# A change to a kernel

A Trainium2 kernel in raw Bass. Each change is traced through the code before it is run; then its result is given, and at the end why.

## The inputs

From the reference program:

~~~python
D_MODEL = 1024
BATCH = 1
SEQ = 512
DEPTH = 2
CHUNK = 64
D_MIX = D_MODEL
A_WIDTH = D_MIX // 4
A_HEADS = 4
A_HEAD_DIM = A_WIDTH // A_HEADS
A_BLOCK = 128
POOL_WINDOWS = (2, 4, 8, 16)
B_WIDTH = D_MIX // 4
B_GROUP_DIM = B_WIDTH // len(POOL_WINDOWS)
C_WIDTH = D_MIX - A_WIDTH - B_WIDTH
C_HEADS = 8
C_HEAD_DIM = C_WIDTH // C_HEADS
ROPE_BASE = 10000.0
IN_COLS = 2 * A_WIDTH + B_WIDTH + 4 * C_WIDTH
D_FF = ((8 * D_MODEL // 3 + 127) // 128) * 128
CONV_WIDTH = 3
EPS = 1e-6
DEPTH_2 = 1
D_RNN = D_MODEL // 2
RNN_BLOCKS = 8
RNN_BLOCK = D_RNN // RNN_BLOCKS
CONV_WIDTH_2 = 4
LRU_C = 8.0
N_HEADS = 8
HEAD_DIM = 64
N_KV = 2
REP = N_HEADS // N_KV
D_ATT = N_HEADS * HEAD_DIM
CMP_LEN = 32
CMP_STRIDE = 16
CMP_HIDDEN = 256
SLC_BLOCK = 64
SLC_TOPK = 16
WINDOW = 512
Q_BLOCK = 64
D_FF_2 = 4 * D_MODEL
NEG = -1e30
FORCED = 1e4
_drawn_inputs = setup_inputs
def setup_inputs(seed=0):
    out = dict(first_inputs(seed))
    for name, value in second_inputs(seed + 1).items():
        if name != "x":
            out[name + "_2"] = value
    return out
def setup_inputs(seed=0):
    import zlib
    import numpy as np
    out = dict(_drawn_inputs(seed))
    spreads = {}
    factors = {'a_vnorm_g': 5.748, 'lru_ba_2': 56.751, 'lru_bx_2': 25.725, 'cmp_pos_k_2': 8.0}
    for name, (base, spread) in spreads.items():
        noise = np.random.default_rng([zlib.crc32(name.encode()), seed]).standard_normal(out[name].shape)
        drawn = base * np.exp(spread * noise) if base else spread * noise
        out[name] = __import__('jax').numpy.asarray(drawn.astype(out[name].dtype))
    for name, factor in factors.items():
        out[name] = (out[name] * factor).astype(out[name].dtype)
    return out
~~~

## The kernel

This version passes the check below. Parts that the changes do not touch are left out, as marked.

~~~python
import numpy as np
import concourse.bass as bass
from concourse import mybir
from contextlib import ExitStack
F32 = mybir.dt.float32
F32R = mybir.dt.float32r
ALU = mybir.AluOpType
ACT = mybir.ActivationFunctionType
AX = mybir.AxisListType
P = 128
S = 512
D = 1024
KT = D // P
LAYERS = 2
NT = S // P
DFF = 2816
GRP = 2 * P
NG = DFF // GRP
# ... lines 19 to 24 left out
SLABW = 2048
RING = 3
ADA_SLABS = 24
# ... lines 28 to 33 left out
CMP0 = Q0 + 2
WO2 = CMP0 + 4
FF0 = WO2 + 4
SLABS = FF0 + 2 * NG2
# ... lines 38 to 46 left out
PC_RCONV = PC_POSTMLP + 8
# ... lines 48 to 53 left out
PC_N = PC_POS + 32
N_CMP = 31
CMPC = 34
KKW = 16 * CMPC + 16
# ... lines 58 to 66 left out
C1_KEEP = 2 * P
# ... lines 68 to 102 left out
    for first in range(2):
# ... lines 104 to 118 left out
def build(nc, weights, ada, params, xin, wsT, bsb_in, bw_in, cst1, cst2, gatew, w2k, w2v_in, lruw, yout):
    ctx = ExitStack()
    with ctx:
# ... lines 122 to 130 left out
        def sem(name):
            return ctx.enter_context(nc.semaphore(name))
        x = keep("x", [P, KT, S])
        xh = keep("xh", [P, KT, S], F32R)
        xl = keep("xl", [P, KT, S], F32R)
        wh = keep("wh", [P, RING, SLABW], F32R)
        raw_at = top[0]
        raw = keep("raw", [P, RING, SLABW])
        wl = at("wl", [P, RING, SLABW], F32R, raw_at)
        prm = keep("prm", [P, PC_N])
        keep1 = keep("keep1", [P, C1_KEEP])
        mod = keep("mod", [P, 48])
        silu_c = keep("silu_c", [P, KT])
        eps = keep("eps", [P, 1])
        std = keep("std", [P, S])
# ... lines 146 to 220 left out
        qc = keep("qc", [P, 2, S])
        gg = keep("gg", [P, 4, S])
        cx = keep("cx", [P, 4, S])
        big = top[0]
        rr = at("rr", [P, 4, S], F32, big)
        ii = at("ii", [P, 4, S], F32, big + 8192)
        mm = at("mm", [P, 4, S], F32, big + 16384)
        kkh = at("kkh", [P, 2, 2, KKW], F32R, big + 24576)
        kkl = at("kkl", [P, 2, 2, KKW], F32R, big + 24576 + size([P, 2, 2, KKW]))
# ... lines 230 to 234 left out
        adab_tail = at("adab_tail", [P, ADA_SLABS - LAYERS * NG, KT, GRP], F32, big)
# ... lines 236 to 241 left out
        ab2 = at("ab2", [P, 2, S], F32, ff_at + 28672)
        assert ff_at + 32768 <= big
        ps = ctx.enter_context(nc.psum_tensor("ps", [P, 8, S], F32))
        def bank(b):
# ... lines 246 to 255 stand in the diff
        silu_c_ready = sem("silu_c_ready")
        lru_exp = sem("lru_exp")
        lru_step = sem("lru_step")
        sq_ready, sq_used = sem("sq_ready"), sem("sq_used")
# ... lines 260 to 284 left out
        ada_loaded, ada_done, ada_evac = sem("ada_loaded"), sem("ada_done"), sem("ada_evac")
# ... lines 286 to 289 left out
        zeroed = sem("zeroed")
        gwh_ready, gw_split = sem("gwh_ready"), sem("gw_split")
        proj2_evac = sem("proj2_evac")
        dup_ready, kkh_ready, kk_split = sem("dup_ready"), sem("kkh_ready"), sem("kk_split")
        gate_ready, gates_sig, gates_ready = sem("gate_ready"), sem("gates_sig"), sem("gates_ready")
        hbias_ready, hid_ready = sem("hbias_ready"), sem("hid_ready")
# ... lines 296 to 299 left out
        decay_ready, aa_ready, uu_ready, scan_ready, rnn_ready = (sem("decay_ready"), sem("aa_ready"), sem("uu_ready"),
                                                              sem("scan_ready"), sem("rnn_ready"))
# ... lines 302 to 305 left out
        sq4_ready, sq4_used, std4_ready, rstd4_ready = sem("sq4_ready"), sem("sq4_used"), sem("std4_ready"), sem("rstd4_ready")
        nt4_ready, nh4_ready, nl4_ready = sem("nt4_ready"), sem("nh4_ready"), sem("nl4_ready")
# ... lines 308 to 316 left out
        vector_counts = (ada_evac, gv_ready, ada_summed, up_scaled, conv_done, ffn_added, sc_done, a_ready, act_split, y2_added, act2_split, ab_ready)
        def past(eng, s, n):
            eng.wait_ge(s, n + 1)
        def col(i, n=1):
            return prm[:, i:i + n] if isinstance(i, int) else prm[:, bass.ds(i, n)]
# ... lines 322 to 335 left out
        def _(sp):
            def load(n, s):
                sp.wait_ge(slab_used, n + 1)
                sp.dma_start(raw[:, s, :], cols_dram(n)).then_inc(raw_loaded[s], 16)
# ... lines 340 to 348 left out
            with sp.Fori(1, SLABS // RING) as i:
                for s in range(RING):
                    load(i * RING + s, s)
            for n in range(SLABS // RING * RING, SLABS):
# ... lines 353 to 356 left out
            sp.wait_ge(stored, 16 * KT)
        @block.gpsimd
        def _(pool):
            pool.memset(kpad[:, :, :, :], 0.0).then_inc(kpad_zero, 1)
# ... lines 361 to 367 stand in the diff
                low(n, n % RING)
        @block.tensor
        def _(pe):
            pe.sem_inc(slab_used, RING)
            for s in tensor_counts:
                pe.sem_inc(s, 1)
# ... lines 374 to 377 left out
            def slab_fm(n, s, b0, fresh=None, half=None, kts=tuple(range(KT)), start=True, stop=True):
# ... lines 379 to 382 left out
                for m, i in order:
# ... lines 384 to 387 left out
                    last = product(bank(b0 + m), wh[:, s, w], wl[:, s, w], xh[:, kt, :], xl[:, kt, :],
# ... lines 389 to 393 left out
            def slab_tm(n, s, b0):
                pe.wait_ge(slab_split, n + 1)
                for i in range(NT):
                    out = ps[:, b0 + i // 2, (i % 2) * GRP:(i % 2 + 1) * GRP]
                    tok = slice(i * P, (i + 1) * P)
                    for kt in range(KT):
                        w = slice(kt * GRP, (kt + 1) * GRP)
                        last = product(out, xh[:, kt, tok], xl[:, kt, tok], wh[:, s, w], wl[:, s, w], kt == 0, kt == KT - 1)
# ... lines 402 to 406 left out
            def sum_added(nk, th, buf):
                pe.wait_ge(sq_added, th * (KT - 2) + (KT - 2))
                pe.matmul(bank(7), ones, std[:, :], start=True, stop=False)
                pe.wait_ge(sq_ready, nk * KT + KT)
                pe.matmul(bank(7), ones, buf[:, 1, :], start=False, stop=True).then_inc(sum_done, 1)
            def ada_part(a):
                past(pe, ada_summed, a + 1)
                past(pe, ada_evac, a)
                for m in range(2):
# ... lines 416 to 422 stand in the diff
                    if c in fm_slabs:
                        pe.wait_ge(fm_evac, l * len(fm_slabs) + fm_slabs.index(c) + 1)
                    else:
                        pe.wait_ge(tm_evac, l * len(tm_slabs) + tm_slabs.index(c) + 1)
                for c in range(W_IN):
# ... lines 428 to 433 left out
                    if c == 0:
                        past(pe, ada_evac, l * NG)
# ... lines 436 to 441 left out
                    if c in (5, 7):
                        src, o = (q, 0) if c == 5 else (k, 4)
# ... lines 444 to 446 left out
                        for i in range(4):
                            if o:
                                pe.wait_ge(rope_part, l * 8 + i + 1)
                            pe.matmul(bank(4 + i), rot, src[:, i, :], start=True, stop=True).then_inc(rot_ready, 1)
# ... lines 451 to 529 left out
                def down(j, par, n, s):
# ... lines 531 to 533 left out
                    for o in range(KT):
                        if o >= 3:
                            past(pe, ffn_added, l * 8 * NG + j * 8 + o - 2)
                        for kt in range(2):
                            w = slice(kt * D + o * P, kt * D + o * P + P)
                            last = product(bank(4 + o % 3), wh[:, s, w], wl[:, s, w], ah[:, par, kt, :], al[:, par, kt, :],
# ... lines 540 to 542 left out
                ada_part(l * NG)
                with pe.Fori(0, (NG - 1) // 2) as it:
                    for v in range(2):
# ... lines 546 to 548 left out
                        down(it * 2 + v, v, n + 2, (MLP0 + 4) % RING)
                        ada_part(l * NG + j)
                down(NG - 1, 0, n0 + (LAYER_SLABS - 1), (LAYER_SLABS - 1) % RING)
            past(pe, ada_evac, LAYERS * NG)
# ... lines 553 to 560 stand in the diff
                if evacs[c]:
                    pe.wait_ge(proj2_evac, evacs[c])
                if c in (5, 6):
                    pe.wait_ge(cx_done, 2 * (c - 4))
                if c == 2:
# ... lines 566 to 577 stand in the diff
                    pe.wait_ge(cx_done, 4)
                    for i in range(4):
                        if c == 5:
                            pe.wait_ge(kk_split, i + 1)
# ... lines 582 to 587 stand in the diff
                for kt in range(KT):
                    last = product(ps[:, 4, i * 24:(i + 1) * 24], xh[:, kt, tok], xl[:, kt, tok], gwh[:, kt, :], gwl[:, kt, :],
                                   kt == 0, kt == KT - 1)
            last.then_inc(gate_ready, 1)
            pe.wait_ge(proj2_evac, 6)
            pe.wait_ge(sig_ready, 8)
            for kv in range(2):
                for part in range(2):
                    n = CMP0 + 2 * kv + part
                    s = n % RING
                    pe.wait_ge(slab_split, n + 1)
                    for a8 in range(8):
                        a = part * 8 + a8
                        mh = kkh[:, kv, :, 2 * a:2 * a + 16 * (CMPC - 1) + 1:16]
                        ml = kkl[:, kv, :, 2 * a:2 * a + 16 * (CMPC - 1) + 1:16]
                        for m in range(2):
                            w = slice(a8 * GRP + m * P, a8 * GRP + m * P + P)
# ... lines 605 to 616 stand in the diff
                                     start=(m == 0 and g == 0), stop=(m == 1 and g == 1))
            last.then_inc(kcv_ready, 1)
            pe.wait_ge(hid_ready, 8)
            for g in range(2):
# ... lines 621 to 625 left out
            pe.wait_ge(std4_ready, 1)
            def attend(r, first):
                def scores(U):
                    g, v = U // 9, U % 9
                    past(pe, sc_done, r * 18 + U - 2 if U >= 3 or not first else 0)
                    if v < 8:
                        i = v % 4
                        w = (i + 1) * P
                        pe.matmul(ps[:, U % 3, 0:w], qc[:, g, i * P:(i + 1) * P], ksw[:, v // 4, 0:w], start=True,
                                  stop=True).then_inc(s2_done, 1)
                    else:
                        for i in range(NT):
                            last = pe.matmul(ps[:, U % 3, i * 32:i * 32 + N_CMP], qc[:, g, i * P:(i + 1) * P], kcT[:, 0:N_CMP],
                                             start=True, stop=True)
                        last.then_inc(s2_done, 1)
                def turn(U):
                    v = U % 9
                    pe.wait_ge(p_ready, r * 18 + U + 1)
                    past(pe, pt_evac, r * 18 + U - 2 if U >= 3 or not first else 0)
# ... lines 645 to 652 left out
                if not first:
# ... lines 654 to 682 left out
            with pe.Fori(1, 4) as r:
# ... lines 684 to 689 left out
            for i in range(4):
                pe.wait_ge(sq4_ready, 4 + i + 1)
                pe.matmul(bank(7), ones, sqb2[:, i % 2, :], start=(i == 0), stop=(i == 3)).then_inc(sq4_used, 1)
# ... lines 693 to 704 left out
            def down2(g, par, n, s):
# ... lines 706 to 708 left out
                for o in range(KT):
                    if o >= 4:
                        past(pe, y2_added, g * 8 + o - 3)
                    for kt in range(2):
                        w = slice(kt * D + o * P, kt * D + o * P + P)
                        last = product(bank(2 + o % 4), wh[:, s, w], wl[:, s, w], ah2[:, par, kt, :], al2[:, par, kt, :],
# ... lines 715 to 717 left out
            with pe.Fori(0, (NG2 - 1) // 3) as it:
# ... lines 719 to 721 left out
                    down2(it * 3 + v, v, n + 1, (FF0 + 2 + 2 * v) % RING)
            down2(NG2 - 1, (NG2 - 1) % 3, SLABS - 1, (SLABS - 1) % RING)
            sum_added(8, 6, sqb2)
        @block.scalar
# ... lines 726 to 733 stand in the diff
            def used(n):
                act.wait_ge(slab_used, n + 1 + RING)
            def ahead(c, base, thirds):
                high(base + c + RING, (c + RING) % RING, thirds + (c + RING) // RING)
            def square(nk, i, buf, src, alone=None, th=None):
# ... lines 739 to 742 left out
                act.activation(buf[:, i % 2, :], src[:, i, :], ACT.Square).then_inc(sq_ready, 1)
            def root(alone=None, th=None):
# ... lines 745 to 748 left out
                act.activation(std[:, :], bank(7), ACT.Sqrt, bias=eps[:, :], scale=1.0 / D).then_inc(std_ready, 1)
            def highs(sk, buf, shift):
                for i in range(KT):
                    act.wait_ge(nt_ready, (sk - 2 * LAYERS) * KT + i + 1)
                    act.activation(xh[:, i, :], buf[:, i % 2, :], ACT.Identity, bias=mod[:, shift + i:shift + i + 1])\
# ... lines 754 to 760 stand in the diff
            act.wait_ge(eps_set, 1)
            high(0, 0, 0)
            for i in range(KT):
# ... lines 764 to 770 stand in the diff
                n0 = l * LAYER_SLABS
                n3 = l * (LAYER_SLABS // RING)
                for i in range(KT):
                    high_x(i, col(l * PC_LN + (PC_L + i)))
                high(n0 + 2, 2, n3)
                root(th=l * 2)
                for c in range(W_IN):
# ... lines 778 to 784 left out
                    if c == 1:
                        act.wait_ge(rt_done, l + 1)
                        act.activation(rtok[:, :], ps[:, 7, 0:NT], ACT.Copy).then_inc(rt_ready, 1)
                        act.wait_ge(rt_ready, l + 1)
                    if c in (1, 2, 7, 8):
                        for i in range(NT):
                            src = ps[:, b0 + i // 2, (i % 2) * GRP:(i % 2 + 1) * GRP]
                            dst = va[:, i, :] if c == 1 else xb[:, i, :] if c == 2 else vr[:, i, (c - 7) * GRP:(c - 6) * GRP]
                            last = act.activation(dst, src, ACT.Gelu_apprx_tanh if c == 1 else ACT.Copy, scale=rtok[:, i:i + 1])
# ... lines 794 to 798 left out
                    if c == 1:
                        act.wait_ge(tm_evac, l * 4 + 1)
                        for i in range(NT):
                            last = act.activation(ya[:, i // 2, (i % 2) * GRP:(i % 2 + 1) * GRP], va[:, i, :], ACT.Square, accum_out=vss[:, 0, i:i + 1])
                        last.then_inc(vss_ready, 1)
                        act.wait_ge(vss_ready, l + 1)
                        act.activation(vss[:, 1, :], vss[:, 0, :], ACT.Sqrt, bias=eps[:, :], scale=1.0 / GRP).then_inc(vstd_ready, 1)
                    ahead(c, n0, n3)
                act.wait_ge(tables_loaded, 16 * 3)
                act.activation(bw_cur[:, :, :].rearrange("p a b -> p (a b)"), cols(bw_f, l * 256, 256), ACT.Copy).then_inc(bw_ready, 1)
                for g in range(4):
                    act.wait_ge(pool_ready, l * 4 + g + 1)
                    h = slice(HD * (g % 2), HD * (g % 2) + HD)
                    act.activation(pooled[h, g // 2, :], ps[h, g, :], ACT.Copy).then_inc(pooled_ready, 1)
                for j in range(2):
                    act.wait_ge(ya_ready, l * 2 + j + 1)
                    act.activation(xh[:, j, :], ya[:, j, :], ACT.Copy).then_inc(mix_hi, 1)
                for j in range(2):
                    act.wait_ge(yb_ready, l * 2 + j + 1)
                    act.activation(xh[:, 2 + j, :], bank(4 + j), ACT.Copy, scale=col(l * PC_LN + (PC_L + 10 + j))).then_inc(mix_hi, 1)
                act.wait_ge(kpad_zero, 1)
                with act.Fori(0, 2) as it:
                    act.wait_ge(rope_done, l * 8 + 8)
                    for p in range(2):
# ... lines 823 to 826 left out
                        act.activation(vcur[:, p, :, :], vr[:, :, bass.ds(it * (2 * P) + p * P, P)], ACT.Copy).then_inc(staged, 1)
                    for p in range(2):
                        for hh in range(2):
                            h = slice(HD * hh, HD * hh + HD)
                            act.wait_ge(pv_done, l * 8 + it * 4 + (2 * p + hh + 4))
                            act.activation(y_f[h, bass.ds(it * (2 * S) + p * S, S)], ps[h, 6 + hh, :], ACT.Copy).then_inc(y_evac, 1)
                for t in range(2):
                    act.wait_ge(gr_ready, l * 4 + t + 1)
                    act.activation(ya[:, t, :], ya[:, t, :], ACT.Sqrt).then_inc(gsd_ready, 1)
                for t in range(2):
                    act.wait_ge(yc_ready, l * 4 + t + 3)
                    act.activation(gsq[:, t, :], y[:, 2 * t + 1, :], ACT.Square).then_inc(gsq_ready, 1)
                for turn, i in enumerate(turn_order):
                    if turn == 2:
                        for t in range(2):
                            act.wait_ge(gr_ready, l * 4 + t + 3)
                            act.activation(gsq[:, t, :], gsq[:, t, :], ACT.Sqrt).then_inc(gsd_ready, 1)
                    act.wait_ge(gm_ready, l * 4 + turn + 1)
                    act.activation(xh[:, 4 + i, :], y[:, i, :], ACT.Copy).then_inc(mix_hi, 1)
# ... lines 846 to 864 left out
                def conv_tap(r, j):
                    c = l * PC_CONVN + j * 16 + (PC_CONV + r * 4)
                    past(act, up_scaled, l * 4 * NG + j * 4 + r + 1)
                    act.activation(cv[:, r, :], upb[:, r, :], ACT.Identity, bias=col(c + 3), scale=col(c + 2)).then_inc(cv_init, 1)
                def mlp_step(j, base, thirds, c, par):
# ... lines 870 to 880 left out
                    for r in range(2):
                        past(act, a_ready, l * 2 * NG + j * 2 + r + 1)
                        act.activation(ah[:, par, r, :], ab[:, r, :], ACT.Copy).then_inc(ah_ready, 1)
                mlp_step(0, n0, n3, MLP0, 0)
                with act.Fori(0, (NG - 1) // 2) as it:
# ... lines 886 to 896 left out
            for dst, src in ((t2[:, :], cst2), (gw[:, :, :], gatew), (w2kp[:, :, :, :], w2k), (w2v[:, :, :], w2v_in),
                             (lru[:, :, :, :], lruw)):
                act.dma_start(dst, src).then_inc(tables2_loaded, 16)
            for t in range(ADA_SLABS - LAYERS * NG):
                act.dma_start(adab_tail[:, t, :, :].rearrange("p k c -> p (k c)"), ada[LAYERS * NG + t, :, :]).then_inc(ada_loaded, 16)
# ... lines 902 to 905 left out
            act.wait_ge(tables2_loaded, 16 * 5)
            act.activation(gwh[:, :, :], gw[:, :, :], ACT.Copy).then_inc(gwh_ready, 1)
            highs(4, nt2, shift=0)
            high(B2 + 2, (B2 + 2) % RING, (B2 + 2) // RING)
# ... lines 910 to 916 stand in the diff
                b0 = 2 * (c % 2)
                for m in range(2):
                    if c == 0:
                        last = act.activation(kcv[:, m, :], bank(b0 + m), ACT.Copy)
                    elif c == 1:
                        last = act.activation(ksw[:, m, :], bank(b0 + m), ACT.Copy)
                    elif c == 2:
                        last = act.activation(vv[:, 2 * m:2 * m + 2, :], ps[:, b0 + m, :].rearrange("p (i d) -> p i d", i=2), ACT.Copy)
                    elif c in (3, 4):
                        i = 2 * (c - 3) + m
                        act.activation(cx[:, i, :], bank(b0 + m), ACT.Identity, bias=col(PC_RCONV + 5 * i + 4),
                                       scale=col(PC_RCONV + 5 * i + 3)).then_inc(cx_init, 1)
                    elif c in (5, 6):
                        last = act.activation(gg[:, 2 * (c - 5) + m, :], bank(b0 + m), ACT.Gelu_apprx_tanh)
                    else:
                        last = act.activation(q2[:, 2 * (c - 7) + m, :], bank(b0 + m), ACT.Copy, scale=-HD ** -0.5)
# ... lines 933 to 938 stand in the diff
                            act.activation(kkh[0:HD, kv, g, 0:S], ps[0:HD, 4 + 2 * kv + g, :], ACT.Copy)
                            act.activation(kkh[HD:P, kv, g, 0:S - 1], ps[HD:P, 4 + 2 * kv + g, 1:S], ACT.Copy)
                            act.activation(kkh[:, kv, g, S:S + 31:2], col(PC_POS + 16 * kv, 16), ACT.Copy).then_inc(kkh_ready, 1)
                if c in (5, 6):
                    for i in range(4):
                        act.wait_ge(lru_ready, 4 * (c - 5) + i + 1)
                        act.activation((rr, ii)[c - 5][:, i, :], bank(4 + i), ACT.Sigmoid, bias=col((PC_BA, PC_BX)[c - 5] + i))\
                           .then_inc(sig_ready, 1)
                if c == 6:
                    act.wait_ge(sig_ready, 8)
                    act.wait_ge(lru_step, 15)
                    for i in range(4):
                        act.activation(mm[:, i, :], rr[:, i, :], ACT.Tanh, scale=lru_c[:, 5, i:i + 1]).then_inc(th_ready, 1)
                    act.wait_ge(th_ready, 4)
                    for i in range(4):
                        act.activation(rr[:, i, :], rr[:, i, :], ACT.Exp, scale=lru_c[:, 4, i:i + 1]).then_inc(decay_ready, 1)
                    for i in range(4):
                        act.activation(mm[:, i, :], mm[:, i, :], ACT.Sqrt, scale=-1.0).then_inc(sqrt_ready, 1)
# ... lines 957 to 976 stand in the diff
                act.wait_ge(hbias_ready, 2 * kv + 2)
                for m in range(2):
                    for g in range(2):
                        act.activation(hid[:, kv, m, g, 0:N_CMP], ps[:, 2 + 4 * kv + m, g * CMPC:g * CMPC + N_CMP],
                                       ACT.Gelu_apprx_tanh, bias=hbias[:, 2 * kv + m:2 * kv + m + 1]).then_inc(hid_ready, 1)
            act.wait_ge(kcv_ready, 1)
            act.activation(kcT[:, 0:N_CMP], ps[:, 4, 0:N_CMP], ACT.Copy).then_inc(kcv_evac, 1)
# ... lines 984 to 990 stand in the diff
                    act.activation(qc[h, g, :], cols(q2_f[h, :], r * S, S), ACT.Copy)
                    act.activation(tsl[:, g, :], alibi, ACT.Copy, scale=cols(slopes, r + 4 * g, 1)).then_inc(staged2, 1)
                def exps(U):
                    past(act, sc_done, r * 18 + U + 1)
                    if U % 9 < 8:
                        w = (U % 9 % 4 + 1) * P
                        act.activation(pb[:, U % 3, 0:w], pb[:, U % 3, 0:w], ACT.Exp, bias=soft[:, 0, U:U + 1], scale=-1.0,
                                       accum_out=soft[:, 1, U:U + 1]).then_inc(exp_done, 1)
                    else:
                        act.activation(pb[:, U % 3, 0:P], pb[:, U % 3, 0:P], ACT.Exp, scale=-1.0).then_inc(exp_done, 1)
                def keep_turned(U):
# ... lines 1002 to 1004 left out
                    if v < 8:
                        i = v % 4
                        act.activation(pt[:, v // 4, 0:i + 1, i * P:(i + 1) * P],
                                       ps[:, 3 + U % 3, 0:(i + 1) * P].rearrange("p (j t) -> p j t", t=P), ACT.Copy)\
                           .then_inc(pt_evac, 1)
                    else:
                        act.activation(ptc[0:N_CMP, :], ps[0:N_CMP, 3 + U % 3, :], ACT.Copy).then_inc(pt_evac, 1)
                past(act, s2_done, r * 18)
                past(act, sc_done, r * 18)
                stage(0)
                for U in range(18):
# ... lines 1016 to 1021 stand in the diff
                        head_out(r - 1, 1)
                    if U == 14:
                        head_out(r, 0)
                keep_turned(16)
                keep_turned(17)
            def head_out(r, g):
                h = slice(HD * g, HD * g + HD)
                act.wait_ge(values_used, r * 6 + 3 * g + 6)
                act.activation(cols(att_f[h, :], r * S, S), ps[h, 6 + g, :], ACT.Copy).then_inc(att_evac, 1)
            attend(0, True)
            with act.Fori(1, 4) as r:
# ... lines 1033 to 1035 left out
            for i in range(4):
                if i >= 2:
                    act.wait_ge(sq4_used, 4 + i - 1)
                act.activation(sqb2[:, i % 2, :], att[:, i, :], ACT.Square).then_inc(sq4_ready, 1)
            act.wait_ge(sq4_used, 8)
            act.wait_ge(rstd4_ready, 1)
            act.activation(std[:, :], bank(7), ACT.Sqrt, bias=eps[:, :], scale=2.0 / D).then_inc(std4_ready, 1)
            for i in range(4):
                act.wait_ge(nt4_ready, 4 + i + 1)
                act.activation(xh[:, 4 + i, :], nt2[:, i % 2, :], ACT.Copy).then_inc(nh4_ready, 1)
            for w in range(4):
                n = WO2 + w
                used(n)
                for m in range(2):
                    act.activation(ymix[:, 2 * w + m, :], bank(2 * (w % 2) + m), ACT.Copy).then_inc(y_ready, 1)
# ... lines 1051 to 1053 left out
                if w < 3:
                    after(n)
# ... lines 1056 to 1061 left out
            after(FF0 - 1)
            def relu_step(g, n, thirds, n_s, par):
# ... lines 1064 to 1068 left out
                for r in range(2):
                    past(act, rl_ready, g * 2 + r + 1)
                    act.activation(ah2[:, par, r, :], rl[:, r, :], ACT.Square).then_inc(ah2_ready, 1)
                if n_s is not None:
                    high(n + RING, n_s, thirds)
            relu_step(0, FF0, (FF0 + RING) // RING, FF0 % RING, 0)
            with act.Fori(0, (NG2 - 1) // 3 - 1) as it:
                for v in range(3):
# ... lines 1077 to 1080 left out
                    high(n + 1 + RING, (c + 1) % RING, it * 2 + (c + 1 + RING) // RING)
            for g in range(NG2 - 3, NG2):
                n = FF0 - 1 + 2 * g
                relu_step(g, n, (n + RING) // RING, n % RING if n + RING < SLABS else None, g % 3)
                used(n + 1)
                after(n + 1)
            for i in range(KT):
                past(act, y2_added, 8 * NG2 - 8 + i + 1)
                square(8, i, sqb2, ymix, th=6)
            root(th=6)
        @block.vector
        def _(dve):
# ... lines 1093 to 1099 stand in the diff
            def lru_op(ins):
                step[0] += 1
                ins.then_inc(lru_step, 1)
                dve.wait_ge(lru_step, step[0])
# ... lines 1104 to 1116 left out
            def add_square(nk, th, i, buf):
                dve.wait_ge(sq_ready, nk * KT + i + 1)
                if i == 1:
                    ins = dve.tensor_tensor(std[:, :], buf[:, 0, :], buf[:, 1, :], ALU.add)
                else:
                    dve.wait_ge(sq_added, th * (KT - 2) + i - 1)
                    ins = dve.tensor_tensor(std[:, :], std[:, :], buf[:, i % 2, :], ALU.add)
                ins.then_inc(sq_added, 1)
            def inverse(nk):
                dve.wait_ge(std_ready, nk + 1)
                dve.reciprocal(rstd[:, :], std[:, :]).then_inc(rstd_ready, 1)
                dve.wait_ge(rstd_ready, nk + 1)
            def low_x(sk, gain):
                for i in range(KT):
                    dve.wait_ge(nh_ready, sk * KT + i + 1)
                    dve.scalar_tensor_tensor(xl[:, i, :], x[:, i, :], gain(i), xh[:, i, :].bitcast(F32), ALU.mult, ALU.subtract)\
                       .then_inc(nl_ready, 1)
            def normalise(nk, sk, buf, gain, shift):
                inverse(nk)
                def low(i):
                    dve.wait_ge(nh_ready, sk * KT + i + 1)
                    dve.scalar_tensor_tensor(xl[:, i, :], buf[:, i % 2, :], mod[:, shift + i:shift + i + 1],
                                             xh[:, i, :].bitcast(F32), ALU.add, ALU.subtract).then_inc(nl_ready, 1)
                for i in range(KT):
# ... lines 1141 to 1143 left out
                    if i >= 1:
                        low(i - 1)
# ... lines 1146 to 1157 left out
            def ada_out(a):
                past(dve, ada_done, a + 1)
                dve.tensor_tensor(cols(mod, a * 2, 2), ps[:, 7, 0:2], col(a * 2 + PC_ADAB, 2), ALU.add).then_inc(ada_evac, 1)
# ... lines 1161 to 1164 left out
            with dve.Fori(0, LAYERS) as l:
# ... lines 1166 to 1199 left out
                for j in range(2):
                    for hh in range(2):
# ... lines 1202 to 1204 left out
                        dve.scalar_tensor_tensor(o, ps[h, 4:8, j * 256 + hh * P:j * 256 + hh * P + P],
                                                 prm[h, bass.ds(l * PC_LN + (PC_L + 8 + j), 1)], b, ALU.mult, ALU.add).then_inc(ya_part, 1)
# ... lines 1207 to 1210 left out
                for j in range(2):
                    dve.wait_ge(mix_hi, l * 8 + j + 1)
                    dve.tensor_tensor(xl[:, j, :], ya[:, j, :], xh[:, j, :].bitcast(F32), ALU.subtract).then_inc(mix_split, 1)
                for j in range(2):
                    dve.wait_ge(mix_hi, l * 8 + j + 3)
                    dve.scalar_tensor_tensor(xl[:, 2 + j, :], bank(4 + j), col(l * PC_LN + (PC_L + 10 + j)),
                                             xh[:, 2 + j, :].bitcast(F32), ALU.mult, ALU.subtract).then_inc(mix_split, 1)
# ... lines 1218 to 1244 left out
                for half in range(2):
# ... lines 1246 to 1259 left out
                    for turn, i, dev in turns:
                        dve.wait_ge(mix_hi, l * 8 + turn + 5)
                        dve.tensor_tensor(xl[:, 4 + i, :], y[:, i, :], xh[:, 4 + i, :].bitcast(F32), ALU.subtract).then_inc(mix_split, 1)
# ... lines 1263 to 1321 left out
                with dve.Fori(0, (NG - 1) // 2) as it:
# ... lines 1323 to 1348 left out
            for i in range(KT):
                dve.scalar_tensor_tensor(x[:, i, :], x[:, i, :], col(PC_FINAL + i), rstd[:, :], ALU.mult, ALU.mult).then_inc(xf_ready, 1)
            past(dve, ada_evac, LAYERS * NG)
            def fold(n, scale, g):
# ... lines 1353 to 1367 stand in the diff
            dve.wait_ge(zeroed, 1)
            for kv in range(2):
                for g in range(2):
                    dve.wait_ge(kkh_ready, 2 * kv + g + 1)
                    b = 4 + 2 * kv + g
                    dve.tensor_tensor(kkl[0:HD, kv, g, 0:S], ps[0:HD, b, :], kkh[0:HD, kv, g, 0:S].bitcast(F32), ALU.subtract)
                    dve.tensor_tensor(kkl[HD:P, kv, g, 0:S - 1], ps[HD:P, b, 1:S], kkh[HD:P, kv, g, 0:S - 1].bitcast(F32), ALU.subtract)
                    dve.tensor_tensor(kkl[:, kv, g, S:S + 31:2], col(PC_POS + 16 * kv, 16), kkh[:, kv, g, S:S + 31:2].bitcast(F32),
                                      ALU.subtract).then_inc(kk_split, 1)
            for c in range(2):
                for tap in (1, 2, 3):
                    for m in range(2):
# ... lines 1380 to 1384 left out
                        dve.scalar_tensor_tensor(cx[:, i, tap:S], ps[:, 2 * ((c + 1) % 2) + m, 0:S - tap],
                                                 col(PC_RCONV + 5 * i + 3 - tap), cx[:, i, tap:S],
# ... lines 1387 to 1389 left out
            for i in range(4):
                dve.tensor_tensor(ii[:, i, :], ii[:, i, :], cx[:, i, :], ALU.mult).then_inc(ix_ready, 1)
            for i in range(4):
                dve.wait_ge(decay_ready, i + 1)
                dve.wait_ge(sqrt_ready, i + 1)
                dve.scalar_tensor_tensor(mm[:, i, :], rr[:, i, :], 1.0, mm[:, i, :], ALU.add, ALU.mult).then_inc(aa_ready, 1)
            for i in range(4):
                dve.wait_ge(aa_ready, i + 1)
                dve.wait_ge(ix_ready, i + 1)
                dve.tensor_tensor(mm[:, i, :], mm[:, i, :], ii[:, i, :], ALU.mult).then_inc(uu_ready, 1)
            for i in range(4):
                dve.wait_ge(uu_ready, i + 1)
                dve.tensor_tensor_scan(cx[:, i, :], rr[:, i, :], mm[:, i, :], 0.0, ALU.mult, ALU.add).then_inc(scan_ready, 1)
            dve.wait_ge(proj2_evac, 5)
            for i in range(4):
                dve.wait_ge(scan_ready, i + 1)
                dve.tensor_tensor(cx[:, i, :], cx[:, i, :], gg[:, i, :], ALU.mult).then_inc(rnn_ready, 1)
            dve.wait_ge(gates_sig, 1)
            dve.tensor_scalar(gates[:, 0, 0:8], gates[:, 0, 0:8], seen, None, ALU.mult).then_inc(gates_ready, 1)
            def branch_norm(b, src, g, buf):
                dve.wait_ge(std4_ready, b + 1)
                dve.reciprocal(rstd[:, :], std[:, :]).then_inc(rstd4_ready, 1)
                dve.wait_ge(rstd4_ready, b + 1)
                def low4(i):
                    dve.wait_ge(nh4_ready, 4 * b + i + 1)
                    dve.tensor_tensor(xl[:, 4 * b + i, :], buf(i), xh[:, 4 * b + i, :].bitcast(F32), ALU.subtract).then_inc(nl4_ready, 1)
                for i in range(4):
                    if 4 * b + i >= 2:
                        dve.wait_ge(nl4_ready, 4 * b + i - 1)
                    dve.scalar_tensor_tensor(buf(i), src[:, i, :], col(g + i), rstd[:, :], ALU.mult, ALU.mult).then_inc(nt4_ready, 1)
# ... lines 1420 to 1422 left out
            dve.wait_ge(rnn_ready, 4)
# ... lines 1424 to 1486 left out
            def post_norm(nk, n, first):
                inverse(nk)
                for i in range(KT + 1):
# ... lines 1490 to 1492 left out
                    if i >= 1:
                        dve.wait_ge(pn_ready, first + i)
# ... lines 1495 to 1525 left out
                    def activation(o):
                        if o in (1, 2):
                            relu_square(it * 3 + (1 + v), o - 1)
                        if o in (3, 4):
                            relu_low(it * 3 + (1 + v), (1 + v) % 3, o - 3)
# ... lines 1531 to 1542 left out
def kernel(**inputs):
# ... lines 1544 to 1576 left out
        for part in range(2):
# ... lines 1578 to 1589 left out
    prm = []
# ... lines 1591 to 1602 left out
    prm = np.ascontiguousarray(np.concatenate(prm, 1))
# ... lines 1604 to 1640 left out
~~~

## The check

Each version is built for the chip and then run in the instruction-level simulator with its race detector on. The run must end, and the outputs must be finite and agree with the reference within bounds. A version can fail by a data race, a semaphore race, a deadlock, NaN or inf, wrong values, a read of memory that it has not written, or a refusal by the build. The simulator fills memory that was never written with NaN and refuses most reads of bytes that still belong to an earlier tile.

## Change 1, to the kernel above

~~~diff
--- before.py
+++ after.py
@@ -246,10 +246,11 @@
             return ps[:, b, :]
         raw_loaded = [sem(f"raw_loaded{s}") for s in range(RING)]
         hi_made = sem("hi_made")
+        hi_copied = sem("hi_copied")
         slab_split = sem("slab_split")
         slab_used = sem("slab_used")
         x_loaded = [sem(f"x_loaded{i}") for i in range(2)]
-        params_loaded = sem("params_loaded")
+        params_loaded, keep1_loaded = sem("params_loaded"), sem("keep1_loaded")
         ws_loaded = sem("ws_loaded")
         tables_loaded = sem("tables_loaded")
         eps_set = sem("eps_set")
@@ -361,7 +362,14 @@
             def low(n, s):
                 pool.wait_ge(hi_made, n + 1)
                 pool.tensor_tensor(wl[:, s, :], raw[:, s, :], wh[:, s, :].bitcast(F32), ALU.subtract).then_inc(slab_split, 1)
-            with pool.Fori(0, SLABS // RING) as i:
+            low(0, 0)
+            pool.wait_ge(raw_loaded[1], 16)
+            pool.tensor_copy(wh[:, 1, :], raw[:, 1, :]).then_inc(hi_copied, 1)
+            pool.wait_ge(hi_copied, 1)
+            pool.sem_inc(hi_made, 1)
+            low(1, 1)
+            low(2, 2)
+            with pool.Fori(1, SLABS // RING) as i:
                 for s in range(RING):
                     low(i * RING + s, s)
             for n in range(SLABS // RING * RING, SLABS):
@@ -416,7 +424,7 @@
                     last = pe.matmul(ps[:, 7, m:m + 1], ada_acc[:, m * P:(m + 1) * P], ones[:, 0:1], start=True, stop=True)
                 last.then_inc(ada_done, 1)
             fm_slabs, tm_slabs = (0, 3, 4, 5, 6, 9, 10), (1, 2, 7, 8)
-            pe.wait_ge(params_loaded, 16 * 2)
+            pe.wait_ge(keep1_loaded, 16)
             with pe.Fori(0, LAYERS) as l:
                 n0 = l * LAYER_SLABS
                 def evacuated(c):
@@ -553,8 +561,6 @@
             sum_added(4, 4, sqb)
             sum_squares(5, 0, sqb2)
             pe.wait_ge(tables2_loaded, 16 * 5)
-            pe.wait_ge(gw_split, 1)
-            pe.wait_ge(zeroed, 1)
             evacs = (None, None, 1, 2, 3, None, None, 4, 5)
             for c in range(CMP0 - B2):
                 n = B2 + c
@@ -566,12 +572,13 @@
                     slab_tm(n, n % RING, 2 * (c % 2))
                 else:
                     slab_fm(n, n % RING, 2 * (c % 2), fresh=(nl_ready, 4 * KT) if c == 0 else None)
-                if c < 2:
-                    ada_part(LAYERS * NG + c)
+                if c in (1, 2):
+                    ada_part(LAYERS * NG + c - 1)
                 if c == 2:
-                    past(pe, ada_evac, ADA_SLABS)
                     for kv in range(2):
                         for g in range(2):
+                            if kv == 1 and g == 1:
+                                past(pe, ada_evac, ADA_SLABS)
                             pe.matmul(bank(4 + 2 * kv + g), dup[:, g * P:(g + 1) * P], kcv[:, kv, :], start=True,
                                       stop=True).then_inc(dup_ready, 1)
                 if c in (5, 6):
@@ -582,6 +589,8 @@
                         else:
                             pe.wait_ge(sig_ready, i + 1)
                         pe.matmul(bank(4 + i), lru[:, c - 5, i, :], cx[:, i, :], start=True, stop=True).then_inc(lru_ready, 1)
+            pe.wait_ge(gw_split, 1)
+            pe.wait_ge(zeroed, 1)
             pe.wait_ge(sig_ready, 5)
             for i in range(NT):
                 tok = slice(i * P, (i + 1) * P)
@@ -605,12 +614,13 @@
                             out = ps[:, 2 + 4 * kv + m, 0:2 * CMPC].rearrange("p (g c) -> p g c", g=2)
                             last = product(out, wh[:, s, w], wl[:, s, w], mh, ml, a == 0, a == 15)
                     last.then_inc(slab_used, 1)
-                    if kv == 1 and part == 0:
+                    if kv == 0 and part == 0:
                         pe.wait_ge(proj2_evac, 7)
                         for i in range(4):
                             pe.wait_ge(sq4_ready, i + 1)
                             pe.matmul(bank(0), ones, rr[:, i, :], start=(i == 0), stop=(i == 3)).then_inc(sq4_used, 1)
             pe.wait_ge(gates_sig, 1)
+            pe.wait_ge(hid_ready, 4)
             for m in range(2):
                 for g in range(2):
                     last = pe.matmul(ps[:, 4, 0:N_CMP], w2kp[:, m, g, :], hid[:, 0, m, g, 0:N_CMP],
@@ -726,8 +736,8 @@
         def _(act):
             for s in scalar_counts:
                 act.sem_inc(s, 1)
-            for dst, src in ((prm[:, :], params), (keep1[:, :], cst1[:, 0:C1_KEEP])):
-                act.dma_start(dst, src).then_inc(params_loaded, 16)
+            act.dma_start(prm[:, :], params).then_inc(params_loaded, 16)
+            act.dma_start(keep1[:, :], cst1[:, 0:C1_KEEP]).then_inc(keep1_loaded, 16)
             def high(n, s, third):
                 act.wait_ge(raw_loaded[s], third * 16 + 16)
                 act.activation(wh[:, s, :], raw[:, s, :], ACT.Copy).then_inc(hi_made, 1)
@@ -754,7 +764,7 @@
                        .then_inc(nh_ready, 1)
             def high_x(i, gain):
                 act.activation(xh[:, i, :], x[:, i, :], ACT.Copy, scale=gain).then_inc(nh_ready, 1)
-            act.wait_ge(params_loaded, 16 * 2)
+            act.wait_ge(params_loaded, 16)
             act.activation(silu_c[:, :], col(PC_C, KT), ACT.Silu).then_inc(silu_c_ready, 1)
             act.wait_ge(lru_step, 1)
             act.activation(lru_c[:, 1, :], lru_c[:, 0, :], ACT.Exp, scale=-1.0).then_inc(lru_exp, 1)
@@ -764,7 +774,6 @@
                 if i % (KT // 2) == 0:
                     act.wait_ge(x_loaded[i // (KT // 2)], 16)
                 square(0, i, sqb, x, th=0)
-            high(1, 1, 0)
             for dst, src in ((t1[:, :], cst1[:, C1_KEEP:C1_N]), (bsb[:, :, :], bsb_in), (bw[:, :, :], bw_in)):
                 act.dma_start(dst, src).then_inc(tables_loaded, 16)
             with act.Fori(0, LAYERS) as l:
@@ -910,7 +919,6 @@
             def after(n):
                 if n + RING < SLABS:
                     high(n + RING, n % RING, (n + RING) // RING)
-            act.wait_ge(zeroed, 1)
             for c in range(CMP0 - B2):
                 n = B2 + c
                 used(n)
@@ -933,6 +941,7 @@
                 if c not in (3, 4):
                     last.then_inc(proj2_evac, 1)
                 if c == 2:
+                    act.wait_ge(zeroed, 1)
                     for kv in range(2):
                         for g in range(2):
                             act.wait_ge(dup_ready, 2 * kv + g + 1)
@@ -957,20 +966,20 @@
                 after(n)
             act.wait_ge(gate_ready, 1)
             act.activation(gates[:, :, :].rearrange("p i c -> p (i c)"), ps[:, 4, 0:NT * 24], ACT.Sigmoid).then_inc(gates_sig, 1)
+            for i in range(4):
+                act.wait_ge(rnn_ready, i + 1)
+                act.activation(rr[:, i, :], cx[:, i, :], ACT.Square).then_inc(sq4_ready, 1)
+            act.wait_ge(sq4_used, 4)
+            act.activation(std[:, :], bank(0), ACT.Sqrt, bias=eps[:, :], scale=2.0 / D).then_inc(std4_ready, 1)
             for kv in range(2):
                 for part in range(2):
+                    if part == 0 and kv == 1:
+                        for i in range(4):
+                            act.wait_ge(nt4_ready, i + 1)
+                            act.activation(xh[:, i, :], mm[:, i, :], ACT.Copy).then_inc(nh4_ready, 1)
                     used(CMP0 + 2 * kv + part)
                     if kv + part < 2:
                         after(CMP0 + 2 * kv + part)
-                    if part == 0 and kv == 1:
-                        for i in range(4):
-                            act.wait_ge(rnn_ready, i + 1)
-                            act.activation(rr[:, i, :], cx[:, i, :], ACT.Square).then_inc(sq4_ready, 1)
-                        act.wait_ge(sq4_used, 4)
-                        act.activation(std[:, :], bank(0), ACT.Sqrt, bias=eps[:, :], scale=2.0 / D).then_inc(std4_ready, 1)
-                        for i in range(4):
-                            act.wait_ge(nt4_ready, i + 1)
-                            act.activation(xh[:, i, :], mm[:, i, :], ACT.Copy).then_inc(nh4_ready, 1)
                 for m in range(2):
                     act.activation(hbias[:, 2 * kv + m:2 * kv + m + 1], ps[:, 2 + 4 * kv + m, POS_COL:POS_COL + 1], ACT.Copy)\
                        .then_inc(hbias_ready, 1)
@@ -984,7 +993,6 @@
             act.wait_ge(kcv_ready, 2)
             act.activation(vcs[0:N_CMP, :], ps[0:N_CMP, 5, 0:P], ACT.Copy).then_inc(kcv_evac, 1)
             act.wait_ge(nl4_ready, 4)
-            after(CMP0 + 3)
             def attend(r, first):
                 def stage(g):
                     h = slice(HD * g, HD * g + HD)
@@ -1016,6 +1024,8 @@
                     exps(U)
                     if U == 0:
                         stage(1)
+                    if U == 3 and first:
+                        after(CMP0 + 3)
                     if U >= 2:
                         keep_turned(U - 2)
                     if U == 5 and not first:
@@ -1093,7 +1103,7 @@
             for s in vector_counts:
                 dve.sem_inc(s, 1)
             dve.memset(eps[:, :], EPS).then_inc(eps_set, 1)
-            dve.wait_ge(params_loaded, 16 * 2)
+            dve.wait_ge(params_loaded, 16)
             dve.wait_ge(silu_c_ready, 1)
             lam = col(PC_LAM, 4)
             step = [0]
@@ -1353,15 +1363,16 @@
                 dve.scalar_tensor_tensor(gains[:, n, :], mod[:, scale:scale + KT], 1.0, col(g, KT), ALU.add, ALU.mult).then_inc(gains_ready, 1)
             for n, (scale, g) in enumerate(((8, PC_PREMIX), (16, PC_POSTMIX), (32, PC_PREMLP))):
                 fold(n, scale, g)
-            dve.memset(kkh[:, :, :, :].bitcast(F32), 0.0)
-            dve.memset(kkl[:, :, :, :].bitcast(F32), 0.0)
-            dve.memset(qc[:, :, :], 0.0).then_inc(zeroed, 1)
             dve.wait_ge(gains_ready, 3)
             normalise(5, 4, nt2, lambda i: gains[:, 0, i:i + 1], shift=0)
             dve.wait_ge(gwh_ready, 1)
             dve.tensor_tensor(gwl[:, :, :], gw[:, :, :], gwh[:, :, :].bitcast(F32), ALU.subtract).then_inc(gw_split, 1)
             for t in range(ADA_SLABS - LAYERS * NG):
                 ada_sum(LAYERS * NG + t, adab_tail[:, t, :, :], ADA_SLABS)
+                if t == 0:
+                    dve.memset(kkh[:, :, :, :].bitcast(F32), 0.0)
+                    dve.memset(kkl[:, :, :, :].bitcast(F32), 0.0)
+                    dve.memset(qc[:, :, :], 0.0).then_inc(zeroed, 1)
                 ada_out(LAYERS * NG + t)
             past(dve, ada_evac, ADA_SLABS)
             fold(3, 40, PC_POSTMLP)
~~~

### Trace

1. The hunks in order.
 - New semaphores `hi_copied` and `keep1_loaded`.
 - Pool peels slabs 0 to 2. It writes `wh[:, 1, :]` itself and raises `hi_made`.
 - PE's prologue waits `keep1_loaded` 16.
 - PE drops `gw_split` and `zeroed` before the second-layer loop and regains both before the gate matmuls.
 - `ada_part` moves from c = 0, 1 to c = 1, 2. The `ada_evac` wait now guards only the dup matmul into bank 7.
 - The sum of squares into bank 0 moves to kv 0, part 0, and `hid_ready` 4 is added.
 - Act splits the parameter DMAs, loses `high(1, 1, 0)`, and waits `zeroed` at c = 2.
 - Act hoists the squares and root, moves the four `xh` copies ahead of `used(CMP0 + 2)`, and moves `after(CMP0 + 3)` into the first `attend`.
 - DVE waits one parameter DMA, and its three memsets move between `ada_sum` and `ada_out` of t = 0.

2. Slab 1 on Pool. `raw_loaded[1]` at 16 means the whole load landed. The copy reads fp32 `raw` and writes F32R `wh`, both in SBUF. `pool.wait_ge(hi_copied, 1)` then holds the Pool queue until the copy completes. `low(1, 1)` reads both and writes `wl`, which lies on `raw`. Each core works on its own partitions, and the wait covers the completion warning. PE reads `wh` slot 1 after `slab_split` 2, which follows that wait.

3. Does a stale count release a `low` too early? `hi_made` now has two raising engines. `low(0, 0)` waits 1; Pool has not raised yet, so only Act's slab 0 can be first. Pool then adds 1, so `low(1, 1)` finds at least 2 whether or not Act has made slab 2. `low(2, 2)` waits 3. Pool's own increment is already in, so two Act increments are needed, and Act's queue gives slabs 0 and 2. The loop's first trip starts with `low(3, 0)`, which needs 4: one from Pool, three from Act (slabs 0, 2, 3). For any later n, the count n + 1 means n Act increments, which again ends at slab n.

4. Is that nevertheless a semaphore race? Act's slab 2 increment and Pool's `sem_inc` are unordered, so the counter may pass 2 by either. Every wait above 1 follows Pool's increment in Pool's own order, and each threshold implies a fixed set of completed writes. Had the copy raised `hi_made` with no `hi_copied` wait, Act's slab 2 could have stood in for it. The detour prevents that. A detector that objects to any two unordered raisers would still complain; this remains the residual risk.

5. Slot reuse. `load(4, 1)` waits for slab 1's use, which follows `low(1, 1)`. Act's `high(4, 1, 1)` asks `raw_loaded[1]` for 32, so dropping Act's first wait loses nothing.

6. Parameters. Act's first use is `col(PC_C, KT)` and DVE's is `col(PC_LAM, 4)`, both in `prm`, covered by 16 on a semaphore with one DMA. PE's `keep1` wait has its own semaphore too. One DMA per semaphore keeps 16 a full count. Left-out lines hide the division of `keep1`; no printed Act or DVE line reads it.

7. Banks 4 to 6 without the early `ada_evac` wait. Their last users are the FFN down products, read by DVE. PE's c = 0 slab waits `nl_ready`, raised by DVE after those reads on a strict FIFO queue. Bank 7 holds the ada columns; `past(pe, ada_evac, ADA_SLABS)` precedes kv 1, g 1, after `ada_part(23)` was issued at c = 2. No collision follows.

8. Can the new ada order lock? DVE finishes normalise, sums 22, memsets, and waits for `ada_done` of 22. PE reaches it after c = 1. DVE then sums 23, which PE takes after c = 2. PE at c = 2 needs `proj2_evac` 1, which Act gives at c = 0 with no `zeroed` wait ahead. Act's later `zeroed` depends only on DVE having summed 22. The chain runs forward.

9. The moved memsets. `kkh` starts at `big + 24576`. `adab_tail` takes 2 × 8 × 256 × 4 = 16384 bytes from `big`, so it ends below. Act's first `kkh` write follows `act.wait_ge(zeroed, 1)`, and DVE waits `zeroed` before `kkl`. `qc` staging is later in Act's queue. PE's slices of `kkh` and `kkl` come after its relocated wait. `gwl` is read only after the relocated `gw_split`. `rr` overwrites the `adab_tail` bytes at c = 5, after dup at c = 2 waited for all 24 evacuations.

10. Squares at kv 0, part 0. Act waits `rnn_ready` i + 1, so the scan's reads of `rr` are finished, then squares `cx`. PE needs bank 0 free: c = 8 used banks 0 and 1 and is the seventh `proj2_evac` (c = 0, 1, 2, 5, 6, 7, 8), matching its wait of 7. Compression at kv 0 uses banks 2 and 3.

11. Does Act's earlier `sq4_used` wait lock PE? PE first finishes slab `CMP0`, whose high was made by `after(CMP0 - 3)`, and increments `slab_used` before the sum. `CMP0 + 1` and `CMP0 + 2` were made in the same loop. Act then resumes, and `after(CMP0)` makes `CMP0 + 3`. No cycle appears. The DVE code between `rnn_ready` and the `branch_norm` calls is partly left out; nothing printed makes it wait on compression.

12. The `xh` copies no longer wait for `used(CMP0 + 2)`. The last printed PE reads of old `xh` are the gates; Act passed `gate_ready`. Compression reads `wh`, `wl`, `kkh` and `kkl`. `xl` follows through `nh4_ready`. `std` is written after bank 0's four matmuls, and PE waits `std4_ready` before attention reuses bank 0.

13. `hid` for kv 0. The earlier order had `sq4_ready` in kv 1 imply those four activations; that implication is gone, but `pe.wait_ge(hid_ready, 4)` replaces it, as four increments belong to kv 0. Bank 4 is guarded by `gates_sig`.

14. `after(CMP0 + 3)` makes slab `WO2 + 2` at U = 3 of the traced first call only. `used(CMP0 + 3)` has already passed, and no other `high` lies between, so `hi_made` keeps slab order. PE's attention uses no slab.

15. Weighing. The data dependences and waits examined all close. The riskiest access is Pool's `wh[:, 1, :]` with the shared `hi_made`; `pool.wait_ge(hi_copied, 1)` and the increment after it on the same queue close it. The forecast is a pass, with a semaphore complaint as the main alternative.

Verdict before the run: it passes the check (chance of passing: 66 in 100).

### Result

The version passed the check.

## Why change 1 passed

A near version failed with a data race:

~~~text
RaceCondition: Single-core race (core 0)
READ(hid_101) without proper synchronization with prior op WRITE(hid_101) which is Activation instruction #609, but this READ is only synchronized with Activation instructions through #605.
Prior Instruction I-5335 : ACT Activation wait:S[hbias_ready]>=2 out=[dt.float32@hid_101_set:[[256, 128], [1, 31]]] in=[dt.float32@ps_set+1024:[[4096, 128], [1, 31]], dt.float32@hbias_102_set:[[4, 128], [1, 1]], 1, 0] func=ActivationFunctionType.Gelu_apprx_tanh  update:S[hid_ready]++1
[cut]
~~~

From that version to this one:

~~~diff
--- before.py
+++ after.py
@@ -621,4 +621,5 @@
                             pe.matmul(bank(0), ones, rr[:, i, :], start=(i == 0), stop=(i == 3)).then_inc(sq4_used, 1)
             pe.wait_ge(gates_sig, 1)
+            pe.wait_ge(hid_ready, 4)
             for m in range(2):
                 for g in range(2):
~~~

The change moves the `rr` sum of squares from kv 1, part 0 to kv 0, part 0. In the old order Act did those squares after kv 0's four Gelu writes of `hid`, so PE's `pe.wait_ge(sq4_ready, i + 1)` also covered those writes. Act now squares before kv 0, so that cover is gone. `pe.wait_ge(gates_sig, 1)` refers to an earlier Act instruction still. The added `pe.wait_ge(hid_ready, 4)` restores the order: kv 0 gives 2 × 2 = 4 increments, and kv 1's come later on Act's queue.

The near version lacks only that line. Its message names `hid` as read by an operation ordered with Act only through #605, while #609 writes it. The writer waits for `hbias_ready` 2, so it is kv 0's first Gelu. The reader is likely the `w2kp` matmul on `hid[:, 0, m, g, 0:N_CMP]`.

The printed order fits: #605 is likely the `high` of slab `CMP0 + 3`, which PE's `slab_split` wait covers. Then come one more `high`, two `hbias` copies and the Gelu, four instructions on.

The rule, from the code and the message: a read on one engine needs a wait that implies its writer on another. The architecture page adds that engines synchronise only through semaphores.

On a chip. No chip run of this version is shown, and a pass in the simulator leaves that open.

The trace in hindsight. The forecast was right, and step 13 decided it: it saw that the moved squares lost the implied order and that `hid_ready` 4 restores it, which the near version's race confirms. Steps 3 and 4 recount correctly: after Pool's single increment, n + 1 means n Act increments, ending at slab n. The pass settles, for the checker, step 4's doubt about two unordered raisers of `hi_made`. Step 11 rested partly on left-out DVE lines before `branch_norm`, step 6 on left-out uses of `keep1`, and step 14 on attention lines only partly printed; the run completed without a complaint about any of them.

To carry over. When a block with a semaphore wait is moved earlier, list the other writes of the signalling engine that the wait used to cover, and check that each later reader still has a wait that implies them.
